# A change to a kernel

A Trainium2 kernel in raw Bass. Each change is traced through the code before it is run; then its result is given, and at the end why.

## The inputs

From the reference program:

~~~python
D_MODEL = 1024
BATCH = 1
SEQ = 1024
DEPTH = 1
CHUNK = 64
Q_BLOCK = 128
FOX_HEAD_DIM = 64
FOX_WIDTH = D_MODEL // 2
FOX_HEADS = FOX_WIDTH // FOX_HEAD_DIM
MLSTM_HEAD_DIM = 128
MLSTM_WIDTH = D_MODEL - FOX_WIDTH
MLSTM_HEADS = MLSTM_WIDTH // MLSTM_HEAD_DIM
MIX_WIDTH = FOX_WIDTH + MLSTM_WIDTH
CONV_WIDTH = 4
D_FF = 2816
N_MOD = 9
EPS = 1e-6
IN_SIZES = (FOX_WIDTH, FOX_WIDTH, FOX_WIDTH, FOX_HEADS,
            MLSTM_WIDTH, MLSTM_WIDTH, MLSTM_WIDTH, MLSTM_WIDTH, MLSTM_HEADS, MLSTM_HEADS)
IN_COLS = sum(IN_SIZES)
kernel_name = 'hymba_fox_mlstm_macaron_adaln'
_drawn_inputs = setup_inputs
def setup_inputs(seed: int = 0) -> dict:
    key = jax.random.key(seed)
    ks = jax.random.split(key, 20)
    f32 = jnp.float32
    def dense(k, shape, fan_in):
        return jax.random.normal(k, shape, f32) * fan_in ** -0.5
    def small(k, shape, s=0.02):
        return jax.random.normal(k, shape, f32) * s
    L = DEPTH
    return {
        'x': jax.random.normal(ks[0], (BATCH, SEQ, D_MODEL), f32),
        'c': jax.random.normal(ks[1], (BATCH, D_MODEL), f32),
        'w_ada': dense(ks[2], (L, D_MODEL, N_MOD * D_MODEL), D_MODEL),
        'b_ada': small(ks[3], (L, N_MOD * D_MODEL)),
        'w_ffn1_in': dense(ks[4], (L, D_MODEL, 2 * D_FF), D_MODEL),
        'w_ffn1_out': dense(ks[5], (L, D_FF, D_MODEL), D_FF),
        'w_mix_in': dense(ks[6], (L, D_MODEL, IN_COLS), D_MODEL),
        'b_fox_f': jnp.linspace(1.0, 5.0, FOX_HEADS, dtype=f32)[None] + small(ks[7], (L, FOX_HEADS), 0.1),
        'b_m_i': small(ks[8], (L, MLSTM_HEADS), 0.1),
        'b_m_f': jnp.linspace(3.0, 6.0, MLSTM_HEADS, dtype=f32)[None] + small(ks[9], (L, MLSTM_HEADS), 0.1),
        'w_conv': dense(ks[10], (L, CONV_WIDTH, 2 * MLSTM_WIDTH), CONV_WIDTH),
        'b_conv': small(ks[11], (L, 2 * MLSTM_WIDTH)),
        'g_mhn': 1.0 + small(ks[12], (L, MLSTM_WIDTH)),
        'w_mix_out': dense(ks[13], (L, MIX_WIDTH, D_MODEL), MIX_WIDTH),
        'w_ffn2_in': dense(ks[14], (L, D_MODEL, 2 * D_FF), D_MODEL),
        'w_ffn2_out': dense(ks[15], (L, D_FF, D_MODEL), D_FF),
        'g_final': 1.0 + small(ks[16], (D_MODEL,)),
    }
def setup_inputs(seed=0):
    import zlib
    import numpy as np
    out = dict(_drawn_inputs(seed))
    spreads = {}
    factors = {'b_m_i': 64.0, 'b_conv': 8.0, 'g_mhn': 24.86, 'g_final': 2.836}
    for name, (base, spread) in spreads.items():
        noise = np.random.default_rng([zlib.crc32(name.encode()), seed]).standard_normal(out[name].shape)
        drawn = base * np.exp(spread * noise) if base else spread * noise
        out[name] = jnp.asarray(drawn.astype(out[name].dtype))
    for name, factor in factors.items():
        out[name] = (out[name] * factor).astype(out[name].dtype)
    return out
~~~

## The kernel

This version passes the check below. Parts that the changes do not touch are left out, as marked.

~~~python
from contextlib import ExitStack
import concourse.bass as bass
from concourse import mybir
F32 = mybir.dt.float32
F32R = mybir.dt.float32r
BF16 = mybir.dt.bfloat16
ALU = mybir.AluOpType
ACT = mybir.ActivationFunctionType
AX = mybir.AxisListType
P = 128
BANK = 512
EPS = 1e-6
NEG = -1e30
class Core:
# ... lines 15 to 28 left out
        self.KD = self.D // P
        self.NS = self.S // P
        self.NH = self.S // BANK
        self.ident = self.sb("ident", [P, P])
# ... lines 33 to 36 left out
        self.h_hi = self.sb("h_hi", [P, self.KD, self.S], F32R)
        self.h_lo = self.sb("h_lo", [P, self.KD, self.S], F32R)
        self.bank = ctx.enter_context(nc.psum_tensor("bank", [P, 8, BANK], F32))
# ... lines 40 to 42 left out
    def at(self, name, shape, kb, dt=F32):
        return self.nc.alloc_sbuf_tensor_at(name, shape, dt, offset=self.origin + int(kb * 1024))
# ... lines 45 to 53 left out
    def mod(self, m):
        return self.mod_rows[m * self.D:(m + 1) * self.D].partition_broadcast(P)
class Norm:
    def __init__(self, core, tag, shift, scale1, junk, xn, first_bank, places=None, dve_tiles=(5, 7)):
# ... lines 58 to 72 left out
    def load(self, sp, m):
        sp.dma_start(self.shift, self.c.mod(m)).then_inc(self.loaded, 16)
        sp.dma_start(self.scale1, self.c.mod(m + 1)).then_inc(self.loaded, 16)
# ... lines 76 to 124 left out
    def keep_hi(self, act, t):
        for half in range(2):
            act.wait_ge(self.turned, 2 * t + half + 1)
            act.copy(self._h(self.c.h_hi, t, half), self._turned(t, half)).then_inc(self.hi_done, 1)
# ... lines 129 to 177 left out
class HalvedInput:
# ... lines 179 to 218 left out
    def cut_hi(self, act, op, ready=None):
        for k in range(4):
# ... lines 221 to 224 left out
            act.copy(self.hi(op, k), self.source(op, k)).then_inc(self.hi_done[op], 1)
    def cut_lo(self, eng, op, after=None, ks=range(4)):
# ... lines 227 to 260 left out
class InWeights:
# ... lines 262 to 266 left out
        self.c, self.buf, self.first = core, buf, first
# ... lines 268 to 321 left out
    def cut_hi(self, act, b, m, freed=None):
# ... lines 323 to 327 left out
        if q >= self.R:
            act.wait_ge(freed, q - self.R + 1)
        act.copy(self.hi(q), self.source(b, m)).then_inc(self.hi_done, 1)
# ... lines 331 to 337 left out
        c, KD, D = core, core.KD, core.D
# ... lines 339 to 351 left out
        at = [c.SMALL]
# ... lines 353 to 370 left out
        self.gate = c.at("ffn_gate", [P, D], c.GATE)
# ... lines 372 to 378 left out
class Start:
# ... lines 380 to 411 left out
        KD, D = self.c.KD, self.c.D
# ... lines 413 to 439 left out
    def pool_part(self, pool):
        c = self.c
        pool.memset(c.ident[:, :], 0.0).then_inc(self.ident_zero, 1)
# ... lines 443 to 457 left out
    def act_part(self, act):
        c, KD = self.c, self.c.KD
# ... lines 460 to 462 left out
        for t in range(c.NS + 2):
# ... lines 464 to 475 left out
            if t >= 2:
                act.wait_ge(self.turned, 2 * (t - 2) + 2)
                act.copy(self.hv.tile(t - 2, 1), self._turned_src(t - 2, 1)).then_inc(self.kept_high, 1)
    def pe_part(self, pe):
        c, KD = self.c, self.c.KD
        pe.wait_ge(self.consts, 3)
        pe.wait_ge(self.small_loaded, 32)
        pe.transpose(c.bank[:, 0, 0:(self.M + 1) * KD], self.brow[:, :],
                     c.ident[0:(self.M + 1) * KD, 0:(self.M + 1) * KD]).then_inc(self.b_turned, 1)
# ... lines 485 to 503 left out
        c, KD, D = self.c, self.c.KD, self.c.D
# ... lines 505 to 528 left out
        c, KD = self.c, self.c.KD
# ... lines 530 to 536 left out
        KD = self.c.KD
# ... lines 538 to 544 left out
        KD, r, piece = self.c.KD, 4 * half + k, self.hv.source(("b12", "b22")[half], k)
# ... lines 546 to 572 left out
        at = slice((b - 1) * self.TILES + 2 * self.c.KD, b * self.TILES + 2 * self.c.KD)
# ... lines 574 to 577 left out
        KD = self.c.KD
# ... lines 579 to 592 left out
class FfnOut:
# ... lines 594 to 615 left out
        self.gate_loaded = s("gate_loaded")
# ... lines 617 to 654 left out
        before = self.ORDER[self.ORDER.index(p) - 1] if p != "p7" else "p6"
# ... lines 656 to 660 left out
    def cut_hi(self, act, n):
# ... lines 662 to 665 left out
        act.copy(self.op(self.buf.a_hi, n), self.a_source(n)).then_inc(self.hi_done, 1)
# ... lines 667 to 670 left out
        act.copy(self.op(self.buf.w_hi, n), self.w_source(n)).then_inc(self.hi_done, 1)
# ... lines 672 to 679 left out
        at = self.ORDER.index(p)
# ... lines 681 to 697 left out
    def evict(self, dve, p, i):
        at, d = self.ORDER.index(p), self.TARGET[p][1]
        e = 4 * at + i
        if e == 0:
            dve.wait_ge(self.gate_loaded, 16)
# ... lines 703 to 705 left out
        dve.tensor_tensor(self.buf.tmp[:, e % 2, :], self.c.bank[:, (4 if p in self.X else 0) + i, :],
                          self.buf.gate[:, d * BANK:(d + 1) * BANK], ALU.mult).then_inc(self.evicted, 1)
    def add(self, dve, p, i):
        at, (h, d) = self.ORDER.index(p), self.TARGET[p]
# ... lines 710 to 716 left out
def ffn(core, tag, buf, halved, weights, w_out, spill, x_dram, gate_row, next_mod=None, g_final=None, out=None,
        start_in=None, after=None, lead=None):
    nc, KD, D, NS = core.nc, core.KD, core.D, core.NS
# ... lines 720 to 746 left out
    with nc.Block() as block:
        @block.sync
        def _(sp):
# ... lines 750 to 788 left out
            for n in range(len(fo.items)):
# ... lines 790 to 793 left out
                if n == 4:
                    sp.dma_start(buf.gate[:, :], core.mod(gate_row)).then_inc(fo.gate_loaded, 16)
# ... lines 796 to 850 left out
        def _(act):
            def keep_s1(b, g):
# ... lines 853 to 855 left out
                act.copy(part(g, S1), core.bank[:, g, :]).then_inc(s1_kept, 1)
# ... lines 857 to 912 left out
        def _(dve):
# ... lines 914 to 946 left out
            def hidden(b, i, dst, nth, c_made, done):
                dve.wait_ge(silu_done, 3 * b + nth)
                dve.wait_ge(c_made, 2 * b + 2)
                dve.tensor_tensor(part(1, dst), part(1, dst), part(0, i), ALU.mult).then_inc(done, 1)
# ... lines 951 to 1060 left out
        def _(pe):
            def product(b, m):
# ... lines 1063 to 1082 left out
                for k in range(4):
# ... lines 1084 to 1086 left out
                    h_hi, h_lo = halved.hi(op, k), halved.lo(op, k)
# ... lines 1088 to 1111 left out
class Chain:
    def __init__(self, eng, sem):
        self.eng, self.sem, self.base, self.done, self.per = eng, sem, 0, 0, 0
    def at(self, i):
        if isinstance(i, int) and i == 0:
            self.start, self.per = self.done, 0
        elif self.per == 0:
            self.per = self.done - self.start
        if not (isinstance(i, int) and i == 0):
            self.base, self.done = i * self.per, self.start
    def leave(self, n):
        self.base, self.done = 0, self.start + n * self.per
    def __call__(self, ins):
        ins.then_inc(self.sem, 1)
        self.done += 1
        self.eng.wait_ge(self.sem, self.base + self.done)
class MixerStart:
    def __init__(self, core, w_mix_in, b_fox_f, b_m_i, b_m_f, w_conv, b_conv, g_mhn):
        KD = core.KD
        FH, MH, TAPS = b_fox_f.shape[1], b_m_i.shape[1], w_conv.shape[1]
        NG = FH + 2 * MH
        self.core, self.biases, self.w_conv, self.b_conv, self.g_mhn = (core, (b_fox_f, b_m_i, b_m_f), w_conv,
                                                                        b_conv, g_mhn)
        self.w_in = w_mix_in.rearrange("a (k p) n -> (a p) k n", p=P)
        self.NG, self.FH, self.MH, self.TAPS, self.FW = NG, FH, MH, TAPS, core.D // 2
# ... lines 1137 to 1148 left out
        self.w_lo_done = [s("w_lo_done0"), s("w_lo_done1")]
# ... lines 1150 to 1153 left out
    def w_load(self, sp, slot, c, src):
        if not (isinstance(c, int) and c == 0):
            sp.wait_ge(self.w_lo_done[slot], c)
        dst = self.raw_w[:, slot, :].rearrange("p (k n) -> p k n", n=src.shape[2])
        sp.dma_start(dst, src).then_inc(self.w_loaded[slot], 16)
    def w_cut_hi(self, act, slot, c, freed=None, is_gated=None, dst=None):
        if is_gated is None:
            act.wait_ge(self.w_loaded[slot], c * 16 + 16)
        else:
            act.wait_ge(*is_gated)
        if freed is not None:
            act.wait_ge(*freed)
        dst = self.w_hi[:, slot, :] if dst is None else dst
        act.copy(dst, self.raw_w[:, slot, :]).then_inc(self.w_hi_done[slot], 1)
    def load(self, sp):
        FH, MH, NG, TAPS, FW, w_in = self.FH, self.MH, self.NG, self.TAPS, self.FW, self.w_in
        COL_F = 3 * FW
        COL_MG = COL_F + FH + 4 * (self.core.D - FW)
        with self.core.nc.allow_non_contiguous_dma(reason="16 gate columns"):
            sp.dma_start(self.gw_raw[:, :, 0:FH], w_in[:, :, COL_F:COL_F + FH]).then_inc(self.small_loaded, 16)
            sp.dma_start(self.gw_raw[:, :, FH:NG], w_in[:, :, COL_MG:COL_MG + 2 * MH]).then_inc(self.small_loaded, 16)
# ... lines 1175 to 1178 left out
        for lo, hi, src in ((0, R0, self.w_conv.rearrange("a w (c p) -> (a w c) p", p=P)),
                            (R0, R1, self.b_conv.rearrange("a (c p) -> (a c) p", p=P)),
                            (R1, R1 + MH, self.g_mhn.rearrange("a (c p) -> (a c) p", p=P))):
            sp.dma_start(self.const_rows[lo:hi, :], src).then_inc(self.small_loaded, 16)
        for piece in range(2):
            self.w_load(sp, piece, 0, w_in[:, 2 * piece:2 * piece + 2, 2 * FW:3 * FW])
    def cut_hi(self, act):
        act.wait_ge(self.small_loaded, 16 * 8)
        act.copy(self.gw[:, :, 0, :], self.gw_raw[:, :, :]).then_inc(self.gw_hi_done, 1)
        self.w_cut_hi(act, 0, 0)
        self.w_cut_hi(act, 1, 0)
def mixer(core, ms, w_mix_in, b_fox_f, b_m_i, b_m_f, w_conv, b_conv, g_mhn, w_mix_out,
          gate_row):
    nc, KD, D, S, NS = core.nc, core.KD, core.D, core.S, core.NS
    FH, MH = b_fox_f.shape[1], b_m_i.shape[1]
    FW = D // 2
    HD = FW // FH
    MW = D - FW
    PAIRS = FH // 2
    TAPS = w_conv.shape[1]
# ... lines 1199 to 1201 left out
    NG = FH + 2 * MH
    NR = FH + MH
# ... lines 1204 to 1206 left out
    w_out = w_mix_out.rearrange("a (k p) n -> (a p) k n", p=P)
    gate_rows = nc.dram_tensor("gate_rows", (NR * S,), F32, kind="Internal").ap()
    raw_w, w_hi, w_lo, gw_raw, gw = ms.raw_w, ms.w_hi, ms.w_lo, ms.gw_raw, ms.gw
    gbias, const_rows = ms.gbias, ms.const_rows
    w_loaded, w_hi_done, w_lo_done, w_used = ms.w_loaded, ms.w_hi_done, ms.w_lo_done, ms.w_used
    small_loaded, gw_hi_done = ms.small_loaded, ms.gw_hi_done
    w_load, w_cut_hi = ms.w_load, ms.w_cut_hi
    sb = lambda n, *a: core.sb(f"mx_{n}", *a, ctx=ms.ctx)
    NCONST = (TAPS + 1) * 2 * MH + MH
    consts = sb("consts", [P, NCONST])
    mask_m = sb("mask_m", [P, P])
    m_total = sb("m_total", [P, MH, NS])
    m_cum = sb("m_cum", [P, MH, NS])
    m_b = sb("m_b", [P, MH, NS])
    yT_fox = sb("yT_fox", [P, PAIRS, S])
# ... lines 1222 to 1239 left out
    x_ready, x_kept = s("x_ready"), s("x_kept")
# ... lines 1241 to 1243 left out
    sig_done, sg_done = s("sig_done"), s("sg_done")
    kt_ready, kw_done = s("kt_ready"), s("kw_done")
    qk_ready, sp_done = s("qk_ready"), s("sp_done")
    u_ready, state_done = s("u_ready"), s("state_done")
    spt_ready, spt_kept = s("spt_ready"), s("spt_kept")
# ... lines 1249 to 1256 stand in the diff
    ident_b = fsb("ident_b", [P, P], BF16)
    v_fox = fsb("v_fox", [P, NS, FW])
    fq_hi, fq_lo = fsb("fq_hi", [P, S], F32R), fsb("fq_lo", [P, S], F32R)
# ... lines 1260 to 1270 left out
    before = esb("before", [P, NS, FH])
# ... lines 1272 to 1284 left out
    yT_ml = core.sb("mx_yT_ml", [P, MH, S], ctx=late)
# ... lines 1286 to 1288 left out
    v_ml = msb("v_ml", [P, NS, MH, V1])
# ... lines 1290 to 1296 left out
    arg = msb("arg", [P, 4, NS])
    mst = msb("mst", [P, NS + 1])
    tiny = msb("tiny", [P, 8, NS])
    sq_junk = msb("sq_junk", [P, P])
# ... lines 1301 to 1306 stand in the diff
    C_V = (0, 0)
    C_F = (2, 2)
    C_MV = (2 + PAIRS, 2 + PAIRS)
    C_M = (4 + PAIRS, 4 + PAIRS)
    C_O = (C_M[0] + MH, C_M[1] + 2 * MH)
    X_PER = 6
    def w_cut_lo(pool, slot, c, hi=None, lo=None):
        hi, lo = (w_hi[:, slot, :], w_lo[:, slot, :]) if hi is None else (hi, lo)
        pool.wait_ge(w_hi_done[slot], c + 1)
        pool.tensor_tensor(lo, raw_w[:, slot, :], hi.bitcast(F32), ALU.subtract).then_inc(w_lo_done[slot], 1)
    def cut_y_lo(eng, k, done):
        src = yT_fox[:, k, :] if k < PAIRS else yT_ml[:, k - PAIRS, :]
        eng.tensor_tensor(core.h_lo[:, k, :], src, core.h_hi[:, k, :].bitcast(F32), ALU.subtract)\
            .then_inc(done, 1)
# ... lines 1321 to 1324 left out
    def token_product(pe, k, t):
        slot, cols = k // 2 % 2, slice(k % 2 * BANK, (k % 2 + 1) * BANK)
        tok = slice(t * P, (t + 1) * P)
        return three(pe, core.bank[:, t, :], core.h_hi[:, k, tok], core.h_lo[:, k, tok],
                     w_hi[:, slot, cols], w_lo[:, slot, cols], k == 0, k == KD - 1)
    def by_token(pe, c, ready, before, done_already=lambda k, t: False):
        for k in range(KD):
            slot = k // 2 % 2
            if k % 2 == 0:
                pe.wait_ge(w_lo_done[slot], c[slot] + k // 4 + 1)
            for t in range(NS):
# ... lines 1336 to 1338 left out
                mm = token_product(pe, k, t)
# ... lines 1340 to 1343 left out
    def by_feature(pe, dst, slot, half):
        tok = slice(half * BANK, (half + 1) * BANK)
        for k in range(KD):
            cols = slice(k * P, (k + 1) * P)
            mm = three(pe, dst, w_hi[:, slot, cols], w_lo[:, slot, cols],
                       core.h_hi[:, k, tok], core.h_lo[:, k, tok], k == 0, k == KD - 1)
# ... lines 1350 to 1361 left out
        at = n % 2 * S if n // 2 % 2 == 0 else 2 * S + n % 2 * (S - P)
# ... lines 1363 to 1366 left out
    with nc.Block() as block:
        @block.sync
        def _(sp):
            for piece in range(2, 4):
                w_load(sp, piece % 2, C_V[0] + piece // 2, w_in[:, 2 * piece:2 * piece + 2, COL_V:COL_V + FW])
            for slot, col in ((0, COL_Q), (1, COL_K)):
                w_load(sp, slot, C_F[slot], w_in[:, :, col:col + P])
# ... lines 1374 to 1376 left out
            def fox_loads(p, first, last):
# ... lines 1378 to 1381 left out
                if not last:
                    for slot, col in ((0, COL_Q), (1, COL_K)):
                        w_load(sp, slot, p + (C_F[slot] + 1), w_in[:, :, bass.ds(p * P + (col + P), P)])
            repeat(sp, PAIRS, fox_loads)
            for piece in range(4):
                w_load(sp, piece % 2, C_MV[0] + piece // 2, w_in[:, 2 * piece:2 * piece + 2, COL_MV:COL_MV + MW])
            def ml_w(h, c, col):
                w_load(sp, min(c, 1), h + C_M[0] if c == 0 else h * 2 + (C_M[1] + c - 1),
                       w_in[:, :, bass.ds(h * P + col, P)])
            def ml_loads(h, first, last):
                if not last:
                    ml_w(h + 1, 0, COL_MK)
                if first:
                    sp.wait_ge(y_done, PAIRS * NS)
# ... lines 1396 to 1399 left out
                if not last:
                    ml_w(h + 1, 1, COL_MQ)
                    ml_w(h + 1, 2, COL_MO)
# ... lines 1403 to 1412 stand in the diff
            pool.wait_ge(gw_hi_done, 1)
            pool.tensor_tensor(gw[:, :, 1, :], gw_raw[:, :, :], gw[:, :, 0, :].bitcast(F32), ALU.subtract)\
                .then_inc(gw_cut, 1)
            w_cut_lo(pool, 0, 0)
# ... lines 1417 to 1423 left out
            pool.tensor_copy(ident_b[:, :], core.ident[:, :]).then_inc(pool_set, 1)
            pool.wait_ge(pool_set, 1)
            for piece in range(1, 4):
                w_cut_lo(pool, piece % 2, C_V[0] + piece // 2)
            w_cut_lo(pool, 0, C_F[0])
            w_cut_lo(pool, 1, C_F[1])
            def fox_cut(p, first, last):
                w_cut_lo(pool, 0, p + (C_F[0] + 1))
                w_cut_lo(pool, 1, p + (C_F[1] + 1))
            repeat(pool, PAIRS, fox_cut)
            for piece in range(2, 4):
                w_cut_lo(pool, piece % 2, C_MV[0] + piece // 2)
            w_cut_lo(pool, 0, C_M[0])
            w_cut_lo(pool, 1, C_M[1])
            w_cut_lo(pool, 1, C_M[1] + 1)
            def ml_cut(h, first, last):
                if not last:
# ... lines 1441 to 1453 stand in the diff
                if not last:
                    w_cut_lo(pool, 1, h * 2 + (C_M[1] + 3))
            repeat(pool, MH, ml_cut)
        @block.scalar
        def _(act):
            link = Chain(act, act_step)
            flat = lambda t: t[:, :, :].rearrange("p k n -> p (k n)")
            for half in range(core.NH):
                act.wait_ge(zrow_ready, half + 1)
                act.copy(zrows[0:2 * NG, half * BANK:(half + 1) * BANK], core.bank[0:2 * NG, 6 + half, :])\
# ... lines 1464 to 1468 left out
            w_cut_hi(act, 0, 1, freed=(w_used[0], 1))
            w_cut_hi(act, 1, 1, freed=(w_used[1], 1))
            w_cut_hi(act, 0, C_F[0], freed=(w_used[0], 2))
            for t in range(0, NS, 2):
                act.wait_ge(v_ready, t + 1)
                act.copy(v_fox[:, t, :], core.bank[:, t, :]).then_inc(v_kept_even, 1)
            w_cut_hi(act, 1, C_F[1], freed=(v_ready, NS))
            def keep_qk(p, g):
# ... lines 1477 to 1480 left out
                else:
                    act.copy(fk_hi[:, half], qk_bank(p, g)).then_inc(fq_kept, 1)
# ... lines 1483 to 1490 left out
            def keep_pt(p, n, first):
# ... lines 1492 to 1495 left out
                act.copy(pt_of(n, 0, w), core.bank[:, 4, 0:w]).then_inc(pt_act, 1)
            def keep_rinv(p, q, first):
# ... lines 1498 to 1500 left out
                act.copy(rinv[:, 2 + q % 2, :], core.bank[:, 6 + q % 2, P:2 * P]).then_inc(rinv_kept, 1)
            def fox_body(p, first, last):
                for q in range(1, NS + 1):
                    if not last and q - 1 in STEP_OF:
                        keep_qk(p + 1, STEP_OF[q - 1])
                    exp_rows(p, 2 * q - 1)
                    if q == 2:
                        w_cut_hi(act, 0, p + (C_F[0] + 1), freed=(fq_ready, p * 4 + 3))
                        w_cut_hi(act, 1, p + (C_F[1] + 1), freed=(fq_ready, p * 4 + 4))
# ... lines 1510 to 1515 left out
                if not last:
                    keep_qk(p + 1, STEP_OF[NS])
                keep_rinv(p, NS - 1, first)
                if not last:
                    exp_rows(p + 1, 0)
            exp_rows(0, 0)
            repeat(act, PAIRS, fox_body)
            w_cut_hi(act, 0, C_MV[0] + 1, freed=(w_used[0], 3))
            w_cut_hi(act, 1, C_MV[1] + 1, freed=(w_used[1], 2))
            w_cut_hi(act, 0, C_M[0], freed=(w_used[0], 4))
            act.wait_ge(y_done, PAIRS * NS)
            for t in range(0, NS, 2):
                act.wait_ge(v_ready, NS + t + 1)
                act.copy(v_ml[:, t, :, 0:P], core.bank[:, t, :].rearrange("p (h v) -> p h v", v=P))\
                    .then_inc(v_kept_even, 1)
            w_cut_hi(act, 1, C_M[1], freed=(v_ready, 2 * NS))
            def keep_x(h, g, first):
                off = (TAPS - 1 if g < 4 else 0) + (g % 2) * BANK
                act.wait_ge(x_ready, h * X_PER + (g + 1))
                if not first and g in (0, 2):
                    act.wait_ge(conv_done, h * 2 + (-1 if g == 0 else 0))
                if not first and g == 4:
                    act.wait_ge(sig_done, h)
                act.copy((pre_k, pre_q, mo)[g // 2][:, off:off + BANK], core.bank[:, g % 4, :])\
                    .then_inc(x_kept, 1)
            for g in range(4):
                keep_x(0, g, True)
            w_cut_hi(act, 1, C_M[1] + 1, freed=(x_ready, 4))
            def ml_body(h, first, last):
                link.at(h)
                bias = lambda c: consts[:, bass.ds(h + (TAPS * 2 * MH + c), 1)]
                if not last:
                    w_cut_hi(act, 0, h + (C_M[0] + 1), freed=(x_ready, h * X_PER + 2))
                keep_x(h, 4, first)
                for i, buf in ((1, mkT[:, 0:S]), (0, mqT[:, :])):
                    act.wait_ge(conv_done, h * 2 + (2 - i))
                    act.activation(buf, buf, ACT.Silu, bias=bias(i * MH)).then_inc(silu_done, 1)
                keep_x(h, 5, first)
                if not last:
                    w_cut_hi(act, 1, h * 2 + (C_M[1] + 2), freed=(x_ready, h * X_PER + 6))
                if not first:
                    act.wait_ge(ybt_kept, h * 2)
# ... lines 1558 to 1563 stand in the diff
                act.wait_ge(args_done, h + 1)
                act.activation(arg[:, :, :], arg[:, :, :], ACT.Exp).then_inc(weights_done, 1)
                act.activation(dec[:, :], dec[:, :], ACT.Exp).then_inc(weights_done, 1)
                if not last:
                    keep_x(h + 1, 0, False)
                    keep_x(h + 1, 1, False)
                for half in range(2):
                    act.wait_ge(spt_ready, h * 2 + 2)
                    act.copy(dec[:, half * BANK:(half + 1) * BANK], core.bank[:, (7, 4)[half], :])\
                        .then_inc(spt_kept, 1)
# ... lines 1574 to 1580 stand in the diff
                    act.mul(o_all[:, j, :], core.bank[:, (6, 4, 6)[r], jj * V1:(jj + 1) * V1],
                            arg[:, 2, j:j + 1]).then_inc(inter_kept, 1)
                for j in range(NS):
                    act.wait_ge(o_done, h * 3 + (j // 3 + 1))
# ... lines 1585 to 1594 stand in the diff
            repeat(act, MH, ml_body)
        @block.vector
        def _(dve):
# ... lines 1598 to 1625 left out
            link(dve.tensor_tensor(rows_in[:, FH:NR, :], gates(z, FH, FH + MH), gates(cum_in, FH + MH, NG),
                                   ALU.subtract))
            link(dve.tensor_copy(m_b[:, :, :], rows_in[:, FH:NR, :]))
            link(dve.tensor_copy(m_total[:, :, :], gates(total, FH + MH, NG)))
            dve.tensor_copy(m_cum[:, :, :], gates(cum_in, FH + MH, NG)).then_inc(rows_ready, 1)
# ... lines 1631 to 1668 left out
            def normalise(p, q):
                dve.wait_ge(rinv_kept, p * NS + (q + 1))
                i = BLOCK[2 * q]
                dve.tensor_tensor(yT_fox[:, bass.ds(p, 1), i * P:(i + 1) * P].rearrange("p a s -> p (a s)"),
                                  core.bank[:, 6 + q % 2, 0:P], rinv[:, 2 + q % 2, :], ALU.mult).then_inc(y_done, 1)
            def fox_body(p, first, last):
                link.at(p)
                for q in range(1, NS + 1):
                    if not last and q - 1 in STEP_OF:
# ... lines 1678 to 1687 left out
                if not last:
                    cut_qk(p + 1, STEP_OF[NS])
                normalise(p, NS - 1)
                if not last:
# ... lines 1692 to 1695 left out
            repeat(dve, PAIRS, fox_body)
            link.leave(PAIRS)
            dve.wait_ge(y_done, PAIRS * NS)
# ... lines 1699 to 1701 left out
            link(dve.memset(mst[:, 0:1], 0.0))
            for t in range(1, NS, 2):
                dve.wait_ge(v_ready, NS + t + 1)
# ... lines 1705 to 1714 stand in the diff
                    dve.wait_ge(num_ready, h * 3)
                for i, src, dst in ((1, pre_k, mkT[:, 0:S]), (0, pre_q, mqT[:, :])):
                    dve.wait_ge(x_kept, h * X_PER + (4 - 2 * i))
                    for w in range(TAPS):
                        tap = consts[:, bass.ds(h + (w * 2 * MH + i * MH), 1)]
# ... lines 1720 to 1744 left out
                dve.wait_ge(sig_done, h + 1)
                dve.tensor_scalar(sg[:, :], sg[:, :], consts[:, bass.ds(h + (TAPS + 1) * 2 * MH, 1)], None,
# ... lines 1747 to 1767 left out
                for r in range(3):
                    j0, j1 = 3 * r, min(3 * r + 3, NS)
                    dve.wait_ge(inter_kept, h * NS + j1)
                    dve.tensor_tensor(o_all[:, j0:j1, :], o_all[:, j0:j1, :],
                                      core.bank[:, (5, 7, 5)[r], 0:(j1 - j0) * V1]
                                      .rearrange("p (c v) -> p c v", v=V1), ALU.add).then_inc(o_done, 1)
                den = o_all[:, :, P:V1].rearrange("p c v -> p (c v)")
# ... lines 1775 to 1784 left out
                link(dve.tensor_tensor(tiny[:, 6, :], tiny[:, 5, :], tiny[:, 2, :], ALU.mult))
                for half in range(2):
                    c4 = slice(4 * half, 4 * half + 4)
# ... lines 1788 to 1795 stand in the diff
                    dve.tensor_tensor(yT_ml[:, bass.ds(h, 1), cols].rearrange("p a s -> p (a s)"),
                                      core.bank[:, (7, 4)[half], :], sg[:, cols], ALU.mult)\
                        .then_inc(ybt_kept, 1)
            repeat(dve, MH, ml_body)
        @block.tensor
        def _(pe):
            pe.wait_ge(small_loaded, 16 * 8)
            pe.transpose(core.bank[:, 1, 0:NCONST], const_rows[:, :], core.ident[0:NCONST, 0:NCONST])\
                .then_inc(const_turned, 1)
            pe.wait_ge(gw_cut, 1)
            for half in range(core.NH):
                tok = slice(half * BANK, (half + 1) * BANK)
                for k in range(KD):
                    pe.matmul(core.bank[0:2 * NG, 6 + half, :], gw[:, k, :, :].rearrange("p a n -> p (a n)"),
                              core.h_hi[:, k, tok], start=(k == 0), stop=False)
# ... lines 1811 to 1813 left out
            for t in range(NS):
                if t % 4 == 0:
                    pe.wait_ge(zrow_kept, t // 4 + 1)
                mm = pe.transpose(core.bank[:, 5, t * 2 * NG:(t + 1) * 2 * NG], zrows[0:2 * NG, t * P:(t + 1) * P],
                                  core.ident[0:2 * NG, 0:2 * NG])
# ... lines 1819 to 1833 left out
            def project_qk(p, g):
                if g % 2:
                    pe.wait_ge(w_lo_done[g // 2], p + (C_F[g // 2] + 1))
# ... lines 1837 to 1840 left out
            pe.transpose(core.bank[0:NR * NS, 6, 0:P], rows_in[:, :, :].rearrange("p r t -> p (r t)"),
                         core.ident[:, :]).then_inc(rows_turned, 1)
# ... lines 1843 to 1864 left out
            def turn_prob(p, n, first):
# ... lines 1866 to 1873 left out
                for j in range(i + 1):
                    mm = pe.transpose(core.bank[:, 4 + j // 4, (j % 4) * P:(j % 4 + 1) * P],
                                      prob[:, n % RP, j * P:(j + 1) * P], core.ident[:, :])
                mm.then_inc(pt_ready, 1)
            def values(p, q, first):
# ... lines 1879 to 1889 left out
                pe.matmul(bank[:, P:2 * P], rinv[:, q % 2, :], core.ident[:, :], start=True, stop=True)\
                    .then_inc(pv_ready, 1)
            def fox_body(p, first, last):
                for q in range(1, NS + 1):
# ... lines 1894 to 1899 left out
                    if q < NS and q in STEP_OF and not last:
# ... lines 1901 to 1905 left out
                if not last:
# ... lines 1907 to 1909 left out
                if not last:
                    scores(p + 1, 0, False)
            scores(0, 0, True)
            for p in range(PAIRS):
                fox_body(p, p == 0, p == PAIRS - 1)
            def mv_waits(k, t):
                if k == 0 and t in (0, 4):
                    if t == 0:
                        pe.wait_ge(logit_done, PAIRS * PER)
                    else:
                        pe.wait_ge(y_done, PAIRS * NS)
            by_token(pe, C_MV, v_ready, mv_waits)
            def project(h, g):
                slot = min(g // 2, 1)
                if g % 2 == 0:
                    pe.wait_ge(w_lo_done[slot], h * 2 + (C_M[1] + g // 2) if slot else h + (C_M[0] + 1))
                if g >= 4:
                    pe.wait_ge(x_kept, h * X_PER + (g - 3))
                elif not (isinstance(h, int) and h == 0):
                    pe.wait_ge(x_kept, h * X_PER - (g == 0))
                by_feature(pe, core.bank[:, g % 4, :], slot, g % 2).then_inc(x_ready, 1)
            pe.wait_ge(v_kept_even, NS)
# ... lines 1932 to 1940 stand in the diff
                pe.wait_ge(silu_done, h * 2 + 2)
                if not first:
                    pe.wait_ge(ybt_kept, h * 2)
                for j in range(NS):
                    mm = pe.transpose(core.bank[:, 4 + j // 4, c_of(j % 4)], mkT[:, c_of(j)], core.ident[:, :])
                    if j % 4 == 3:
                        mm.then_inc(kt_ready, 1)
                for j in range(NS):
                    mm = pe.matmul(core.bank[:, 6 + j // 4, c_of(j % 4)], mqT[:, c_of(j)], mkT[:, c_of(j)],
                                   start=True, stop=True)
                    if j % 4 == 3:
# ... lines 1952 to 1957 stand in the diff
                    if j == 6:
                        pe.wait_ge(sp_done, h * 2 + 1)
                    mm = pe.matmul(core.bank[:, 4 + j // 3, (j % 3) * V1:(j % 3 + 1) * V1], kw_c[:, c_of(j)],
# ... lines 1961 to 1966 left out
                for j in range(NS):
                    mm = pe.transpose(core.bank[:, (7, 4)[j // 4], c_of(j % 4)], dec[:, c_of(j)],
                                      core.ident[:, :])
                    if j % 4 == 3:
# ... lines 1971 to 1976 stand in the diff
                    if r == 0:
                        pe.wait_ge(spt_kept, h * 2 + 2)
                    if r == 2:
                        pe.wait_ge(o_done, h * 3 + 1)
                    for j in range(3 * r, min(3 * r + 3, NS)):
                        cols = slice((j % 3) * V1, (j % 3 + 1) * V1)
                        pe.matmul(core.bank[:, num_b, cols], dec[:, c_of(j)],
                                  v_ml[:, j, bass.ds(h, 1), :].rearrange("p a v -> p (a v)"),
                                  start=True, stop=True)
                        mm = pe.matmul(core.bank[:, int_b, cols], mqT[:, c_of(j)], states[:, j, :],
                                       start=True, stop=True)
                    mm.then_inc(num_ready, 1)
# ... lines 1989 to 2007 stand in the diff
class OutProjection:
    def __init__(self, core, ms, halved, weights, kept, w_mix_out, x_spill, next_mod):
        self.c, self.ms, self.hv, self.weights, self.x_spill, self.next_mod = core, ms, halved, weights, x_spill, next_mod
        self.yT_fox, self.yT_ml, self.gate, self.C_O = kept
        self.w_out = w_mix_out.rearrange("a (k p) n -> (a p) k n", p=P)
# ... lines 2013 to 2017 left out
        self.gated, self.y_hi, self.y_lo = s("gated"), s("y_hi"), s("y_lo")
# ... lines 2019 to 2025 left out
    def at(self, n):
        return n % 2, self.C_O[n % 2] + n // 2
    def sync(self, sp):
        ms, NS = self.ms, self.c.NS
        for n in range(2, 8):
            dh, piece = n // 4, n % 4
            ms.w_load(sp, *self.at(n), self.w_out[:, 2 * piece:2 * piece + 2, dh * BANK:(dh + 1) * BANK])
        self.norm.load(sp, self.next_mod)
        sp.wait_ge(self.ready, NS)
        for slot in range(2):
            sp.wait_ge(ms.w_lo_done[slot], self.C_O[slot] + 4)
# ... lines 2037 to 2040 left out
        sp.wait_ge(self.norm.turned, 2 * NS)
    def wait_stored(self, eng):
        for sem in self.stored:
# ... lines 2044 to 2050 stand in the diff
            pool.tensor_tensor(lo, ms.raw_w[:, slot, :], hi.bitcast(F32), ALU.subtract)\
                .then_inc(ms.w_lo_done[slot], 1)
        for t in range(NS):
            norm.inverse(pool, t)
# ... lines 2055 to 2067 left out
    def scalar(self, act, keep_s1):
        ms, norm, NS, KD = self.ms, self.norm, self.c.NS, self.c.KD
        for k in range(KD // 2, KD):
            act.copy(self.c.h_hi[:, k, :], self.yT_ml[:, k - KD // 2, :]).then_inc(self.y_hi, 1)
        for n, freed in ((2, (ms.w_used[0], 5)), (3, (ms.w_used[1], 3))):
            ms.w_cut_hi(act, *self.at(n), freed=freed, is_gated=(self.gated, n - 1))
        for n in range(4, 8):
            ms.w_cut_hi(act, *self.at(n), is_gated=(self.gated, n - 1), dst=self.out_w(n)[0])
# ... lines 2076 to 2093 left out
    def vector(self, dve):
        norm, NS, KD = self.norm, self.c.NS, self.c.KD
        for k in range(KD // 2, KD):
            dve.wait_ge(self.y_hi, k - KD // 2 + 1)
            dve.tensor_tensor(self.c.h_lo[:, k, :], self.yT_ml[:, k - KD // 2, :], self.c.h_hi[:, k, :].bitcast(F32),
                              ALU.subtract).then_inc(self.y_lo, 1)
        for n in range(2, 8):
            gate_out(self.ms, dve, self.gate, n, self.C_O).then_inc(self.gated, 1)
# ... lines 2102 to 2116 left out
    def three(self, pe, dst, k, t, w_hi, w_lo):
        c, tok = self.c, slice(t * P, (t + 1) * P)
        pe.matmul(dst, c.h_hi[:, k, tok], w_hi, start=(k == 0), stop=False)
        pe.matmul(dst, c.h_hi[:, k, tok], w_lo, start=False, stop=False)
        return pe.matmul(dst, c.h_lo[:, k, tok], w_hi, start=False, stop=(k == c.KD - 1))
    def tensor(self, pe, product):
        c, ms, NS, KD = self.c, self.ms, self.c.NS, self.c.KD
        for k in range(KD):
            slot = k // 2 % 2
# ... lines 2126 to 2132 stand in the diff
                cols = slice(k % 2 * BANK, (k % 2 + 1) * BANK)
                mm = self.three(pe, c.bank[:, t, :], k, t, ms.w_hi[:, slot, cols], ms.w_lo[:, slot, cols])
                if k == KD - 1:
                    mm.then_inc(self.ready, 1)
            if k % 2 and k < KD - 1:
                mm.then_inc(ms.w_used[slot], 1)
        for t in range(NS + 2):
            if t < NS:
                if t == 0:
                    for slot in range(2):
                        pe.wait_ge(ms.w_lo_done[slot], self.C_O[slot] + 4)
# ... lines 2144 to 2155 left out
        NS, norm, made = self.c.NS, self.norm, self.hv.made
# ... lines 2157 to 2164 left out
def gate_out(ms, eng, gate, n, C_O):
    slot, c, dh = n % 2, C_O[n % 2] + n // 2, n // 4
    eng.wait_ge(ms.w_loaded[slot], 16 * (c + 1))
    piece = ms.raw_w[:, slot, :].rearrange("p (k n) -> p k n", k=2)
    cols = gate[:, dh * BANK:(dh + 1) * BANK]
    return eng.tensor_tensor(piece, piece, cols.unsqueeze(1).to_broadcast([P, 2, BANK]), ALU.mult)
def program(nc, x, c, w_ada, b_ada, w_ffn1_in, w_ffn1_out, w_mix_in, b_fox_f, b_m_i, b_m_f,
            w_conv, b_conv, g_mhn, w_mix_out, w_ffn2_in, w_ffn2_out, g_final, out):
    with ExitStack() as ctx:
        core = Core(nc, ctx, x)
# ... lines 2175 to 2180 left out
        ms = MixerStart(core, w_mix_in, b_fox_f, b_m_i, b_m_f, w_conv, b_conv, g_mhn)
        ffn(core, "f1", buf, halved, ffn1_weights, w_ffn1_out, hidden, x[0], 2, next_mod=3,
            start_in=(x, c, w_ada, b_ada), after=ms)
        core.end_part()
        kept = mixer(core, ms, w_mix_in, b_fox_f, b_m_i, b_m_f, w_conv, b_conv, g_mhn, w_mix_out, 5)
        core.end_part()
        lead = OutProjection(core, ms, halved, ffn2_weights, kept, w_mix_out, x_spill, 6)
# ... lines 2188 to 2205 left out
~~~

## The check

Each version is built for the chip and then run in the instruction-level simulator with its race detector on. The run must end, and the outputs must be finite and agree with the reference within bounds. A version can fail by a data race, a semaphore race, a deadlock, NaN or inf, wrong values, a read of memory that it has not written, or a refusal by the build. The simulator fills memory that was never written with NaN and refuses most reads of bytes that still belong to an earlier tile.

## Change 1, to the kernel above

~~~diff
--- before.py
+++ after.py
@@ -1249,8 +1249,8 @@
     num_ready, inter_kept, o_done = s("num_ready"), s("inter_kept"), s("o_done")
     sq_done, var_done, rpow_done = s("sq_done"), s("var_done"), s("rpow_done")
     yb_done, ybt_ready, ybt_kept = s("yb_done"), s("ybt_ready"), s("ybt_kept")
-    gate_loaded, gated = s("gate_loaded"), s("gated_pool")
-    y_hi, y_lo_pool, y_lo = s("y_hi"), s("y_lo_pool"), s("y_lo")
+    gate_loaded, gate_row_loaded, gated = s("gate_loaded"), s("gate_row_loaded"), s("gated_pool")
+    y_hi, y_lo_pool = s("y_hi"), s("y_lo_pool")
     fox = ExitStack()
     fsb = lambda n, *a: core.sb(f"mx_{n}", *a, ctx=fox)
     mask_f = fsb("mask_f", [P, P], BF16)
@@ -1301,6 +1301,7 @@
     ml.close()
     late.close()
     gate = mo
+    gate_0 = core.at("mx_gate_0", [P, BANK], 204.375)
     states = mkT[:, :].rearrange("p (c v) -> p c v", v=V1)
     o_all = kw[:, :].rearrange("p (c v) -> p c v", v=V1)
     kw_c = kw[:, 0:S]
@@ -1403,10 +1404,12 @@
             for c, col in ((0, COL_MK), (1, COL_MQ), (2, COL_MO)):
                 ml_w(0, c, col)
             repeat(sp, MH, ml_loads)
-            sp.wait_ge(sig_done, MH)
-            sp.dma_start(gate[:, :], core.mod(gate_row)).then_inc(gate_loaded, 16)
+            sp.dma_start(gate_0[:, :], core.mod(gate_row)[:, 0:BANK]).then_inc(gate_loaded, 16)
             for n in range(2):
                 w_load(sp, n, C_O[n], w_out[:, 2 * n:2 * n + 2, 0:BANK])
+            sp.wait_ge(sig_done, MH)
+            sp.dma_start(gate[:, :], core.mod(gate_row)).then_inc(gate_row_loaded, 16)
+            sp.wait_ge(gate_row_loaded, 16)
         @block.gpsimd
         def _(pool):
             link = Chain(pool, pool_step)
@@ -1441,13 +1444,17 @@
                     w_cut_lo(pool, 0, h + (C_M[0] + 1))
                     w_cut_lo(pool, 1, h * 2 + (C_M[1] + 2))
                 else:
+                    pool.wait_ge(gate_loaded, 16)
+                    gate_out(ms, pool, gate_0, 0, C_O).then_inc(gated, 1)
+                    w_cut_lo(pool, 0, C_O[0])
                     for k in range(2):
                         pool.wait_ge(y_hi, k + 1)
                         cut_y_lo(pool, k, y_lo_pool)
-                    pool.wait_ge(gate_loaded, 16)
-                    for n in range(2):
-                        gate_out(ms, pool, gate, n, C_O).then_inc(gated, 1)
-                    w_cut_lo(pool, 0, C_O[0])
+                    gate_out(ms, pool, gate_0, 1, C_O).then_inc(gated, 1)
+                    w_cut_lo(pool, 1, C_O[1])
+                    for k in range(2, PAIRS):
+                        pool.wait_ge(y_hi, k + 1)
+                        cut_y_lo(pool, k, y_lo_pool)
                 pool.wait_ge(var_done, h + 1)
                 pool.tensor_tensor(tiny[:, 5, :], tiny[:, 4, :], core.neg_half[:, :], ALU.pow)\
                     .then_inc(rpow_done, 1)
@@ -1558,6 +1565,7 @@
                 act.wait_ge(x_kept, h * X_PER + X_PER)
                 act.activation(sg[:, :], mo[:, :], ACT.Sigmoid).then_inc(sig_done, 1)
                 if last:
+                    w_cut_hi(act, 0, C_O[0], freed=(x_ready, h * X_PER + 4), is_gated=(gated, 1))
                     act.wait_ge(x_ready, MH * X_PER)
                     for k in range(2):
                         act.copy(core.h_hi[:, k, :], yT_fox[:, k, :]).then_inc(y_hi, 1)
@@ -1574,7 +1582,9 @@
                 if not last:
                     keep_x(h + 1, 2, False)
                 if last:
-                    w_cut_hi(act, 0, C_O[0], freed=(x_ready, MH * X_PER), is_gated=(gated, 1))
+                    w_cut_hi(act, 1, C_O[1], freed=(x_ready, MH * X_PER), is_gated=(gated, 2))
+                    for k in range(2, PAIRS):
+                        act.copy(core.h_hi[:, k, :], yT_fox[:, k, :]).then_inc(y_hi, 1)
                 for j in range(NS):
                     r, jj = j // 3, j % 3
                     act.wait_ge(num_ready, h * 3 + (r + 1))
@@ -1585,10 +1595,6 @@
                     link(act.activation(sq_junk[:, :], o_all[:, j, 0:P], ACT.Square,
                                         accum_out=tiny[:, 0, j:j + 1]))
                 act.activation(sq_junk[:, 0:NS], tiny[:, 0, :], ACT.Copy).then_inc(sq_done, 1)
-                if last:
-                    w_cut_hi(act, 1, C_O[1], freed=(x_ready, MH * X_PER), is_gated=(gated, 2))
-                    for k in range(2, PAIRS):
-                        act.copy(core.h_hi[:, k, :], yT_fox[:, k, :]).then_inc(y_hi, 1)
                 if not last:
                     keep_x(h + 1, 3, False)
                     w_cut_hi(act, 1, h * 2 + (C_M[1] + 3), freed=(x_ready, h * X_PER + (X_PER + 4)))
@@ -1705,10 +1711,6 @@
                 dve.tensor_copy(v_ml[:, t, :, 0:P], core.bank[:, t, :].rearrange("p (h v) -> p h v", v=P))\
                     .then_inc(v_kept_odd, 1)
             chunks = lambda t: t.rearrange("p (c s) -> p c s", s=P)
-            def cut_y(ks):
-                for k in ks:
-                    dve.wait_ge(y_hi, k + 1)
-                    cut_y_lo(dve, k, y_lo)
             def ml_body(h, first, last):
                 link.at(h)
                 if not first:
@@ -1788,8 +1790,6 @@
                     dve.tensor_tensor(o_all[:, c4, 0:P], o_all[:, c4, 0:P],
                                       tiny[:, 6, c4].unsqueeze(2).to_broadcast([P, 4, P]), ALU.mult)\
                         .then_inc(yb_done, 1)
-                if last:
-                    cut_y(range(2, PAIRS))
                 for half in range(2):
                     dve.wait_ge(ybt_ready, h * 2 + (half + 1))
                     cols = slice(half * BANK, (half + 1) * BANK)
@@ -1932,9 +1932,25 @@
             pe.wait_ge(v_kept_odd, NS)
             for g in range(4):
                 project(0, g)
+            def turn_out(done):
+                for j in range(NS):
+                    if j % 4 == 0:
+                        pe.wait_ge(yb_done, done + (j // 4 + 1))
+                    mm = pe.transpose(core.bank[:, (7, 4)[j // 4], j % 4 * P:(j % 4 + 1) * P], o_all[:, j, 0:P],
+                                      core.ident[:, :])
+                    if j % 4 == 3:
+                        mm.then_inc(ybt_ready, 1)
+            def out_fox(k):
+                if k % 2 == 0:
+                    pe.wait_ge(w_lo_done[k // 2], C_O[k // 2] + 1)
+                pe.wait_ge(y_lo_pool, k + 1)
+                for t in range(NS // 2):
+                    token_product(pe, k, t)
             def ml_body(h, first, last):
                 c_of = lambda j: slice(j * P, (j + 1) * P)
                 project(h, 4)
+                if not first:
+                    turn_out(h * 2 - 2)
                 project(h, 5)
                 if not last:
                     project(h + 1, 0)
@@ -1952,6 +1968,10 @@
                         mm.then_inc(qk_ready, 1)
                 if not last:
                     project(h + 1, 1)
+                else:
+                    pe.wait_ge(x_kept, MH * X_PER)
+                    out_fox(0)
+                    out_fox(1)
                 for j in range(NS - 1):
                     if j in (0, 3):
                         pe.wait_ge(kw_done, h * 2 + 2)
@@ -1971,6 +1991,8 @@
                         mm.then_inc(spt_ready, 1)
                 if not last:
                     project(h + 1, 2)
+                else:
+                    out_fox(2)
                 pe.wait_ge(state_done, h * NS + NS)
                 for r in range(3):
                     num_b, int_b = ((5, 6), (7, 4), (5, 6))[r]
@@ -1989,19 +2011,8 @@
                 if not last:
                     project(h + 1, 3)
                 else:
-                    pe.wait_ge(x_kept, MH * X_PER)
-                    pe.wait_ge(w_lo_done[0], C_O[0] + 1)
-                    for k in range(2):
-                        pe.wait_ge(y_lo_pool, k + 1)
-                        for t in range(NS // 2):
-                            token_product(pe, k, t)
-                for j in range(NS):
-                    if j % 4 == 0:
-                        pe.wait_ge(yb_done, h * 2 + (j // 4 + 1))
-                    mm = pe.transpose(core.bank[:, (7, 4)[j // 4], c_of(j % 4)], o_all[:, j, 0:P],
-                                      core.ident[:, :])
-                    if j % 4 == 3:
-                        mm.then_inc(ybt_ready, 1)
+                    out_fox(3)
+                    turn_out(h * 2)
             repeat(pe, MH, ml_body)
     ms.close()
     return yT_fox, yT_ml, gate, C_O
@@ -2044,7 +2055,7 @@
             eng.wait_ge(sem, 64)
     def gpsimd(self, pool):
         ms, norm, weights, NS = self.ms, self.norm, self.weights, self.c.NS
-        for n in range(1, 8):
+        for n in range(2, 8):
             slot, c = self.at(n)
             hi, lo = self.out_w(n) if n >= 4 else (ms.w_hi[:, slot, :], ms.w_lo[:, slot, :])
             pool.wait_ge(ms.w_hi_done[slot], c + 1)
@@ -2126,7 +2137,7 @@
             if k % 2 == 0:
                 pe.wait_ge(ms.w_lo_done[slot], self.C_O[slot] + k // 4 + 1)
             for t in range(NS):
-                if k < 2 and t < NS // 2:
+                if k < KD // 2 and t < NS // 2:
                     continue
                 if t == 0 and k >= KD // 2:
                     pe.wait_ge(self.y_lo, k - KD // 2 + 1)
~~~

### Trace

1. Inventory, in diff order.
- Semaphores: `gate_row_loaded` is new; mixer `y_lo` goes.
- `gate_0`: a new [P, 512] fp32 tile at 204.375 KiB.
- SP: loads `gate_0` and slot 0/1 pieces C_O before the `sig_done` wait; the full `gate` follows with its own wait.
- Pool, last head: `gate_out` 0, lo 0, y_lo 0-1, `gate_out` 1, lo 1, y_lo 2-3.
- ACT, last head: hi 0 right after the sigmoid; hi 1 and y_hi 2-3 move ahead of the `act.mul` loop.
- DVE: `cut_y` goes.
- PE: `turn_out` of head h-1 moves after `project(h, 4)`; `out_fox(0..3)` writes banks 0-3 at three places in the last head.
- OutProjection: pool starts at n=2; PE skips k<4, t<4.

2. Constants. PAIRS = 4, MH = 4, NS = 8, KD = 8, X_PER = 6. `C_M = (8, 8)` and `C_O = (12, 16)`. Head 3 is the last.

3. Does SP overwrite live raw pieces? `w_load(sp, 0, 12)` waits `w_lo_done[0]` >= 12. Pool in body 2 runs `w_cut_lo(pool, 0, 2 + 9)`, the twelfth. Slot 1 waits 16; body 2 runs cut `2*2 + 8 + 3 = 15`, the sixteenth. Each lo cut waited for its hi cut, so both readers of raw are finished. Neither load needs anything from head 3.

4. `gate` aliases `mo`. Its DMA still follows `sp.wait_ge(sig_done, MH)`, so the last sigmoid has read `mo`. Its only remaining printed readers are in OutProjection (`gate_out(self.ms, dve, self.gate, n, ...)`, n from 2). `sp.wait_ge(gate_row_loaded, 16)` keeps SP in the Block until the full increment. The Trainium skill's DMA page says that only the full 16 means that all data landed, and here one DMA owns that semaphore.

5. `gate_0`: the writer is the DMA, 16 on `gate_loaded`; the reader is Pool after `pool.wait_ge(gate_loaded, 16)`. For n = 0 and 1, `dh = n // 4 = 0`, so columns 0:512 are all of the tile. Is it disjoint from live tiles? It ends at 206.375 KiB past the origin; the origin and the `sb` layout are left out, so the overlap cannot be formed. On SP it comes after `ml_loads`, whose first trip waits `y_done` 32, so fox-era yT production at least is over. Open, without evidence against it.

6. Pool, head 3, against ACT. Pool gates slot 0 (`gated` 1) after `w_loaded[0]` >= 208, then waits `w_hi_done[0]` >= 13. ACT gives it after the sigmoid, with `freed=(x_ready, 22)`. Slot 0's last users are `project(3, 0)` and `(3, 1)`, increments 19 and 20, so 22 covers them. `w_lo` slot 0 is written after ACT's hi, hence also after 22.

7. ACT then waits `x_ready` 24, when no projection reads `h_hi` or `h_lo` any longer, and writes y_hi 1, 2. Pool cuts y_lo 0, 1 after those. Pool gates slot 1 (`gated` 2) and waits `w_hi_done[1]` >= 17. ACT makes it after the two `spt_kept` copies, `freed` x_ready 24, which covers `project(3, 4)` and `(3, 5)`, the last users of slot 1. y_hi 3, 4 follow at once, then Pool's y_lo 3, 4, then `var_done`. `var_done` comes from DVE after `o_done`, later still.

8. Can PE, ACT and Pool wait in a ring? PE runs `out_fox(0)` and `(1)`: `w_lo_done[0]` 13 and `y_lo_pool` 1, 2 need only ACT up to y_hi 2. That point needs the `silu_done` work, `ybt_kept` 6, sigmoid and x_ready 24, all from PE work earlier than `out_fox`. Then PE makes the states and the `spt_ready` transposes. `out_fox(2)` needs `w_lo_done[1]` 17 and `y_lo_pool` 3; ACT reaches those after `spt_ready` 8, which PE incremented before. `out_fox(3)` needs `y_lo_pool` 4, and nothing on that path waits for `num_ready` of this head. The final `turn_out(6)` needs yb_done 7, 8, which follow rpow on Pool; Pool has then passed the y_lo cuts. No ring.

9. The deferred `turn_out(h*2 - 2)`. Body 1: `project(1, 4)` needs `w_lo_done[1]` >= 2 + 8 + 2 = 12. Pool in body 0 cuts index 11, giving 12, after its rpow. Its hi waits x_ready 10, which is `project(1, 3)` at the end of PE body 0. `x_kept` 7 comes from `keep_x(1, 0)` in ACT body 0. So `project(1, 4)` never waits for the ybt of head 0. `turn_out(0)` waits yb_done 1, 2; DVE, stopped at ybt_ready 1, has already issued both. Middle body 2 waits yb_done 3, 4; body 3 waits 5, 6, and the last call 7, 8.

10. Does ACT demand the deferred result too early? `keep_x(h, 5)` needs x_ready h*6+6, made after `turn_out`; only then does ACT wait `ybt_kept` h*2. DVE starts body h after its own ybt step, so conv and silu come later than `turn_out`, while `keep_x(h, 4)` needs only `sig_done` h. No circular dependence here either.

11. Is `o_all` (`kw`) overwritten before the deferred transposes read it? DVE reaches body h only past ybt_ready 2h, which PE attaches to those transposes. ACT's sigmoid and everything after it follow `ybt_kept` 2h. Some kw writers are left out, but kw_done work needs `kt_ready`, which PE gives after `pe.wait_ge(ybt_kept, h * 2)`.

12. Banks. `turn_out` uses 7 and 4. In body h only projections, in banks 0 and 1, come between it and the `ybt_kept` wait that precedes the bank 4-7 writes. Those banks' previous readers, inter_kept and o_done, precede yb_done.

13. `out_fox` uses banks 0-3. `pe.wait_ge(x_kept, 24)` covers ACT's reads of all four. Other work of head 3 stays in 4-7 (kt 4, 5; qk 6, 7; states 4-6; spt 7, 4; num 5, 6, 7, 4). The Trainium skill's PSUM page says that `first_mm` clears its own 2 KiB bank only, so the open groups in 0-3 survive the matmuls in between. k = 0 starts; OutProjection continues t<4 from k = 4, because `k < KD // 2 and t < NS // 2` skips exactly k = 0..3. For t>=4 it still runs every k from the start flag, with `mm` defined.

14. Handover. Pool's n=1 lo cut moved into the mixer, and the later loop begins at 2, so `w_lo_done[1]` still counts 17 once. `w_used` increments remain at k = 1, 3, 5. The removed DVE `cut_y` wrote h_lo 2, 3; Pool writes them now, and PE waits `y_lo_pool` 3, 4. The moved operands are SBUF-only on Pool, so no PSUM rule is touched. `h*2 - 2 + 1` is a register expression of the same sort as `c * 16 + 16` on a computed c.

15. Weighing. No ordered pair was lost and no cycle found. The riskiest new access is the `gate_0` DMA, whose bytes rest on left-out layout; its reader is closed by `pool.wait_ge(gate_loaded, 16)`. The riskiest ordering is `out_fox(2)` on ACT's second hi cut, closed by `spt_ready` being incremented before it. The forecast is a pass.

Verdict before the run: it passes the check (chance of passing: 79 in 100).

### Result

The version passed the check. It also gave the right result on a Trainium2 chip.

## Why change 1 passed

A near version failed with a semaphore race:

~~~text
SemaphoreRace: SP (I-7883) increments semaphore 184:mx_gate_loaded from 16 to 32 and is not ordered after Pool (I-7979)'s wait for it >= 16, which can be met by SP (I-7877) (incremented it to 16) and also by this update: on hardware the wait may pass after either.
~~~

From that version to this one:

~~~diff
--- before.py
+++ after.py
@@ -1250,5 +1250,5 @@
     sq_done, var_done, rpow_done = s("sq_done"), s("var_done"), s("rpow_done")
     yb_done, ybt_ready, ybt_kept = s("yb_done"), s("ybt_ready"), s("ybt_kept")
-    gate_loaded, gated = s("gate_loaded"), s("gated_pool")
+    gate_loaded, gate_row_loaded, gated = s("gate_loaded"), s("gate_row_loaded"), s("gated_pool")
     y_hi, y_lo_pool = s("y_hi"), s("y_lo_pool")
     fox = ExitStack()
@@ -1409,5 +1409,6 @@
                 w_load(sp, n, C_O[n], w_out[:, 2 * n:2 * n + 2, 0:BANK])
             sp.wait_ge(sig_done, MH)
-            sp.dma_start(gate[:, :], core.mod(gate_row)).then_inc(gate_loaded, 16)
+            sp.dma_start(gate[:, :], core.mod(gate_row)).then_inc(gate_row_loaded, 16)
+            sp.wait_ge(gate_row_loaded, 16)
         @block.gpsimd
         def _(pool):
~~~

The place most easily broken is Pool's `pool.wait_ge(gate_loaded, 16)` before it reads `gate_0`. The change loads the gate row twice: 512 columns early into `gate_0`, and the full row into `gate` after `sp.wait_ge(sig_done, MH)`.

In the near version both loads ended in `.then_inc(gate_loaded, 16)`. SP's second DMA waits for ACT's last sigmoid. That sigmoid does not depend on Pool's wait, so the increment from 16 to 32 could come before or after the wait. This is what the message says: the wait "can be met by" the first update "and also by this update". The deciding rule behind the message: when one increment already meets a wait, a later increment that could also meet it must be ordered after the wait or after the increments that the wait counted. Here it was ordered after neither, since SP did not wait for its first gate DMA before it issued the second.

The Trainium skill's DMA page adds the chip's side. When two DMAs in flight share a semaphore, the later one's early engine completions can fill the count before the earlier data has landed. The near version on a chip is not run.

`.then_inc(gate_row_loaded, 16)` leaves `gate_loaded` with one DMA, so 16 means that `gate_0` has landed. `sp.wait_ge(gate_row_loaded, 16)` makes SP wait for the full row, which `OutProjection` reads later. The kernel before the change had a single gate DMA on `gate_loaded`, so it had no second increment.

The trace in hindsight. Steps 4 and 5 decided it: each gate load has its own semaphore, and Pool waits for the full 16 of the one that fills `gate_0`. Neither step spelled out what sharing `gate_loaded` would have done.

Step 10 is false in "`keep_x(h, 4)` needs only `sig_done` h": the code also waits `x_ready` for h*6+5, given by `project(h, 4)`. PE issues that before `turn_out`, so the step's conclusion stands.

The pass settles step 5's open doubt about the bytes of `gate_0`. That step rested on left-out layout, and step 11 partly on left-out writers of `kw`.

To carry over. When a load is split into two DMAs, check every wait on the old semaphore: if the first DMA's increment alone already meets that wait, and the second DMA's increment is ordered neither after that wait nor after the increments that the wait counts, the two loads cannot share the semaphore as the code stands; a separate semaphore for each load cures it.
